# A change to a kernel

A Trainium2 kernel in raw Bass. Each change is traced through the code before it is run; then its result is given, and at the end why.

## The inputs

From the reference program:

~~~python
D_MODEL = 1024
BATCH = 1
SEQ = 256
DEPTH = 1
CHUNK = 64
RET_HEADS = 4
RET_HEAD_DIM = D_MODEL // 8
RET_WIDTH = RET_HEADS * RET_HEAD_DIM
POOL_WINDOWS = (2, 4, 8, 16)
POOL_GROUPS = len(POOL_WINDOWS)
POOL_GROUP_DIM = D_MODEL // 8
POOL_WIDTH = POOL_GROUPS * POOL_GROUP_DIM
MIX_WIDTH = RET_WIDTH + POOL_WIDTH
IN_WIDTH = 4 * RET_WIDTH + POOL_WIDTH
D_FF = ((8 * D_MODEL // 3 + 127) // 128) * 128
CONV_WIDTH = 3
ROPE_BASE = 10000.0
LN_EPS = 1e-5
RMS_EPS = 1e-6
DEEPNORM_ALPHA = (2.0 * DEPTH) ** 0.25
DEEPNORM_BETA = (8.0 * DEPTH) ** -0.25
Q_BLOCK = 128
HG_HEADS = 8
HG_DK = 128
HG_DV = D_MODEL // HG_HEADS
HG_KW = HG_HEADS * HG_DK
HG_VW = HG_HEADS * HG_DV
FOX_HEADS = 8
FOX_DH = 128
FOX_W = FOX_HEADS * FOX_DH
MEM_LEN = 256
MEM_HEADS = 4
MEM_DH = D_MODEL // MEM_HEADS
D_FF_2 = 2816
N_BRANCH = 2
EPS = 1e-6
IN_SPLITS = [HG_KW, HG_KW, HG_VW, HG_VW, FOX_W, FOX_W, FOX_W, FOX_HEADS, N_BRANCH * D_MODEL]
IN_COLS = sum(IN_SPLITS)
def setup_inputs(seed=0):
    out = dict(first_inputs(seed))
    for name, value in second_inputs(seed + 1).items():
        if name != "x":
            out[name + "_2"] = value
    return out
def setup_inputs(seed=0):
    import zlib
    import numpy as np
    out = dict(_drawn_inputs(seed))
    spreads = {}
    factors = {'conv_b': 8.0, 'b_gate_2': 8.0, 'ffn2_pre_g_2': 3.106, 'ffn2_post_g_2': 4.236}
    for name, (base, spread) in spreads.items():
        noise = np.random.default_rng([zlib.crc32(name.encode()), seed]).standard_normal(out[name].shape)
        drawn = base * np.exp(spread * noise) if base else spread * noise
        out[name] = __import__('jax').numpy.asarray(drawn.astype(out[name].dtype))
    for name, factor in factors.items():
        out[name] = (out[name] * factor).astype(out[name].dtype)
    return out
~~~

## The kernel

This version passes the check below. Parts that the changes do not touch are left out, as marked.

~~~python
from contextlib import ExitStack
import numpy as np
import concourse.bass as bass
from concourse import mybir
ALU = mybir.AluOpType
ACT = mybir.ActivationFunctionType
F32 = mybir.dt.float32
F32R = mybir.dt.float32r
BF16 = mybir.dt.bfloat16
U8 = mybir.dt.uint8
AX_X = mybir.AxisListType.X
P = 128
S = 256
TT = S // P
D = 1024
KC = D // P
NB = 512
# ... lines 18 to 21 left out
CHUNK = 64
WIDTHS = (2, 4, 8, 16)
HH = 8
HALF = HH // 2
# ... lines 26 to 28 left out
SLOTS = 6
# ... lines 30 to 48 left out
NORMS = ("ret0", "ret1", "ret2", "ret3", "ln1", "ln2", "ffn1_pre", "ffn1_post", "mix_pre", "hg",
         "mem_kv", "mix_post", "mem_pre", "mem_post", "ffn2_pre", "ffn2_post")
BLOCKS = (("win1", 5), ("wout1", 2), ("up1", FB), ("down1", 0), ("upA", FB), ("downA", 0),
          ("win2", 18), ("brA", 2), ("brB", 2), ("mk", 2), ("wout2", 2), ("mva", 1), ("mq", 2), ("mvb", 1), ("mo", 2),
          ("upB", FB), ("downB", 0))
WIN1 = (("q", 0), ("k", 512), ("p", 2048), ("v", 1024), ("g", 1536))
WIN2 = (("f", 1024), ("f", 1536), ("q", 0), ("q", 512), ("i", 2048), ("i", 2560),
        ("fq", 4096), ("fq", 4608), ("fk", 5120), ("fk", 5632), ("fv", 6144), ("fv", 6656),
        ("g", 3072), ("g", 3584), ("gate", 7176), ("gate", 7688), ("gate", 8200), ("gate", 8712))
# ... lines 58 to 63 stand in the diff
    HG_SLOT[8 + len(HG_STEPS) // 2 * _hf + _k].append(_n)
FOX_SLOT = {u: [] for u in range(36)}
# ... lines 66 to 77 left out
PAIR_START = {"mq": 1, "mvb": 1}
def pair_plan():
    out, used = {}, [0, 0]
    for name, k in BLOCKS:
        for j in range(TOKEN_UP1 if name == "up1" else k or 2):
            pair = (j + PAIR_START.get(name, 0)) % 2
# ... lines 84 to 91 stand in the diff
        n = len(order)
        bank = 4 + n % 4 if bank is None else bank
        order.append(key)
        out[key] = (n, bank, used[bank])
        used[bank] += 1
# ... lines 97 to 110 left out
    for tt in range(TT):
# ... lines 112 to 121 left out
    for u in range(36):
# ... lines 123 to 139 left out
        for n in FOX_SLOT[u]:
            if n < HH:
                use(("fs", n))
            if 1 <= n < HH + 1:
                use(("fp", n - 1))
            if n >= 2:
# ... lines 146 to 153 stand in the diff
    splits("f2")
    for j in range(FB):
        use(("hB", j), 4 + j % 2)
    return out
HALVES = {"wout1": (1, 0), "mo": (0, 1)}
HALF_ORDER = {"wout1": ((1, 1), (0, 1), (0, 0), (1, 0)), "mo": ((0, 0), (1, 0), (0, 1), (1, 1))}
UNIT = unit_starts()
PAIR = pair_plan()
AUX = aux_plan()
NS = {name: TT * n for n, name in enumerate(NORMS)}
NS["mix_half"] = NS["ret0"]
def build(nc, dram, out_dram):
    ctx = ExitStack()
    with ctx:
        nc_sem = {}
        def sem(name):
            if name not in nc_sem:
                nc_sem[name] = ctx.enter_context(nc.semaphore(name))
            return nc_sem[name]
        base = -(-nc.sbuf_base // 512) * 512
        top = nc.sbuf_top
        marks = {}
        def place(name, shape, dt, at):
            size = int(np.prod(shape[1:])) * {F32: 4, F32R: 4, BF16: 2, U8: 1}[dt]
            marks[name] = (at, at + size)
            assert base <= at and at + size <= top, (name, at, size, top)
            return nc.alloc_sbuf_tensor_at(name, shape, dt, offset=at)
        KB = 1024
        raw = place("raw", [P, SLOTS, 4 * NB], F32, base)
        rest = place("rest", [P, SLOTS, 4 * NB], F32R, base)
        high = place("high", [P, SLOTS, 4 * NB], F32R, base + 48 * KB)
        x = place("x", [P, TT, D], F32, base + 96 * KB)
        y = place("y", [P, TT, D], F32, base + 104 * KB)
        xt_high = place("xt_high", [P, KC, S], F32R, base + 112 * KB)
        xt_rest = place("xt_rest", [P, KC, S], F32R, base + 120 * KB)
        gains = place("gains", [P, GSLOTS, D], F32, base + 128 * KB)
        at = base + 140 * KB
        small = {}
        for name, shape, dt in (
# ... lines 193 to 199 left out
            at = -(-marks[name][1] // 32) * 32
# ... lines 201 to 204 left out
        sums, roots, recips = small["sums"], small["roots"], small["recips"]
        moments, meanvar, eps = small["moments"], small["meanvar"], small["eps"]
        area = -(-at // 256) * 256
        for name, shape, after in (("convw", [P, FC * 3], 0), ("convb", [P, FC], 288), ("pscale", [P, 4], 384),
                                   ("lbl", [P, 2, HH], 416), ("flb", [P, HH], 480), ("lb", [P, 4, HH], 512)):
# ... lines 210 to 212 left out
        junk_a = place("junk_a", [P, TT, D], F32, area)
# ... lines 214 to 270 left out
        junk_h = place("junk_h", [P, TT, D], F32, area + 38 * KB)
        at_high = place("at_high", [P, KC, S], F32R, area + 38 * KB)
        at_rest = place("at_rest", [P, KC, S], F32R, area + 16 * KB)
        fbias = place("fbias", [P, P + S], F32R, area + 62 * KB)
        junk_m = place("junk_m", [P, TT, NB], F32, area + 8 * KB)
# ... lines 276 to 290 stand in the diff
        unit_high, unit_rest, unit_used = sem("unit_high"), sem("unit_rest"), sem("unit_used")
        pair_taken = [sem(f"pair_taken{n}") for n in range(2)]
# ... lines 293 to 302 left out
        tile_done = sem("tile_done")
# ... lines 304 to 315 left out
        def x_at(name, tt, q=1):
            return x_count[name] - 2 * TT + 2 * tt + q + 1
        def normed_at(name, tt, q=1):
# ... lines 319 to 332 left out
        def taken(name, j):
            n, used = PAIR[name, j]
            return n, used + 1
# ... lines 336 to 341 left out
        def gain_of(u):
            for n, name in enumerate(("upA", "upB")):
                if UNIT[name] <= u < UNIT[name] + 2 * FB:
                    half = (u - UNIT[name]) % 2
                    return small["wgain"][:, n, 4 * half:4 * half + 4]
            return None
        PRODUCT_OF = {"ffn1_post": "downA", "mem_post": "mo", "ffn2_post": "downB"}
        TILE_SIGNALS = (("wout1", 2), ("down1", 3), ("downA", 3), ("wout2", 1), ("mo", 2), ("downB", 3))
        def product_at(name, tt, n):
            before = sum(k for other, k in TILE_SIGNALS[:[o for o, _ in TILE_SIGNALS].index(name)])
            if name == "wout2":
                return (tile_done, before + 1) if tt == 0 else (unit_used, filled(name, 1))
            if tt == 0:
                return tile_done, before + n + 1
            if n == 1:
                return unit_used, filled(name, 1)
            return (tile_done, before + 3) if name.startswith("down") else (unit_used, filled(name, 1) - 1)
# ... lines 359 to 464 left out
                pool.wait_ge(sem("level_ready"), n)
# ... lines 466 to 503 left out
        def _(pe):
# ... lines 505 to 524 left out
            def wait_pair(name, j):
                n, used = PAIR[name, j]
                if used:
                    pe.wait_ge(pair_taken[n], used)
            def half_block(name, j, half, th=xt_high, tr=xt_rest, between=None):
                if half == 0:
                    wait_pair(name, j)
                tiles = [chunk_products(name, j, half, tt, th, tr) for tt in range(TT)]
                unit(UNIT[name] + 2 * j + half, [tiles[tt][k] for k in range(4) for tt in range(TT)], between)
# ... lines 534 to 573 left out
            def full_block(name, j, th=xt_high, tr=xt_rest):
                half_block(name, j, 0, th, tr)
                half_block(name, j, 1, th, tr)
# ... lines 577 to 615 left out
            def wait_taken(*keys):
                for key in keys:
                    _, bank, used = AUX[key]
                    pe.wait_ge(aux_taken[bank], used + 1)
            def transposes(key, sources, then=None):
                out = aux(key)
                for n, src in enumerate(sources):
                    mm = pe.transpose(out[:, n * P:(n + 1) * P], src, ident[:, :])
                mm.then_inc(aux_done, 1)
# ... lines 625 to 821 left out
                pe.wait_ge(sem("level_ready"), n + 1)
# ... lines 823 to 841 left out
            def level_outputs(hf):
                wait_taken(*(("lv", hf, v, g) for v in (0, *LEVELS, 128) for g in range(1 if v else 2)))
                for tt in range(TT):
                    out = aux(("hgo", hf, tt))
                    for h in range(HALF):
# ... lines 847 to 850 left out
                        else:
                            pe.matmul(o, ha[:, 2, h, :], hi_[:, 0, c], start=True, stop=False)
                            mm = pe.matmul(o, ha[:, 0, h, :], hi_[:, 1, c], start=False, stop=True)
                    mm.then_inc(aux_done, 1)
            def fox(n):
                if n < HH:
# ... lines 857 to 860 left out
                    for tt in range(TT):
                        o = out[:, 0:P] if tt == 0 else out[:, P:P + S]
                        w = (tt + 1) * P
                        mm = pe.matmul(o, fqT[:, n, tt * P:(tt + 1) * P], fkT[:, n, 0:w], start=False, stop=(tt == TT - 1))
# ... lines 865 to 876 left out
            for u in range(36):
                j, half = divmod(u, 2)
# ... lines 879 to 887 left out
                if u == 7:
                    out = aux(("flog", 1))
                    pe.wait_ge(sem("flog_ready"), 2)
                    for tt in range(TT):
                        mm = pe.transpose(out[0:FROWS, tt * P:(tt + 1) * P], flogs[:, tt, :], ident[:, :])
                    mm.then_inc(aux_done, 1)
                if u >= 2 and half == 1 and WIN2[j - 1][0] in ("f", "q", "fq", "fk"):
                    n, count = taken("win2", j - 1)
                    pe.wait_ge(pair_taken[n], count)
# ... lines 897 to 918 left out
            full_block("brA", 0, at_high, at_rest)
            full_block("brA", 1, at_high, at_rest)
            pe.wait_ge(sem("fo_rest"), 4)
            full_block("brB", 0)
            token_groups("memn", lambda tt, c: mem[:, tt, c * P:(c + 1) * P],
# ... lines 924 to 956 stand in the diff
                transposes(("mp", h), [mp[h % 2][:, tt, t * P:(t + 1) * P] for t in range(TT) for tt in range(TT)])
            def mem_outputs(h):
                wait_taken(("mp", h))
                out = aux(("mo", h))
# ... lines 961 to 970 stand in the diff
            def last_heads():
                pe.wait_ge(pair_taken[PAIR["mvb", 0][0]], taken("mvb", 0)[1])
# ... lines 973 to 984 stand in the diff
            mem_scores(3)
            half_block("mvb", 0, 1, mt_high, mt_rest, lambda: mem_transposes(2))
            mem_transposes(3)
            wait_taken(("mo", 0), ("mo", 1))
            alternate("mo", 0, 0, last_heads)
            wait_pair("mo", 1)
            def before_mo(tt, k):
                if (tt, k) == (0, 1):
                    wait_taken(("mo", 2), ("mo", 3))
                if (tt, k) == (1, 2):
                    tile_transposes("f2", from_x, f2_ready, 0, (0,))
            by_tiles(UNIT["mo"] + 1, lambda tt: [(k, chunk_products("mo", (1, 0, 1)[k], int(k > 0), tt),
                                                  unit_used if tt else tile_done if k else None) for k in range(3)], before_mo)
# ... lines 998 to 1000 left out
        def _(act):
# ... lines 1002 to 1004 left out
            def step(ins):
                ins.then_inc(mine, 1)
                steps[0] += 1
            def settle():
                act.wait_ge(mine, steps[0])
            def split_to(n):
                while split[0] < min(n, UNIT["end"]):
                    u = split[0]
                    act.wait_ge(unit_landed[u % SLOTS], 32 * (u // SLOTS + (u % SLOTS > 1)))
                    if u >= SLOTS:
                        act.wait_ge(unit_used, u - SLOTS + 1)
                    c = slice(0, 4 * NB)
                    g = gain_of(u)
                    if g is None:
                        act.activation(high[:, u % SLOTS, c], raw[:, u % SLOTS, c], ACT.Copy).then_inc(unit_high, 1)
                    else:
                        for k in range(4):
                            c = slice(k * NB, (k + 1) * NB)
                            ins = act.activation(high[:, u % SLOTS, c], raw[:, u % SLOTS, c], ACT.Copy, scale=g[:, k:k + 1])
                            if k < 3:
                                step(ins)
                        ins.then_inc(unit_high, 1)
                    split[0] += 1
# ... lines 1028 to 1031 left out
            def group_to_high(key, dst):
                src = aux(key)
                if len(dst.shape) == 3:
                    src = src.rearrange("p (k n) -> p k n", k=dst.shape[1])
                act.activation(dst, src, ACT.Copy).then_inc(group_high, 1)
# ... lines 1037 to 1042 left out
            def take(key, dst, **how):
                _, bank, _ = AUX[key]
                src = aux(key)[:, 0:int(np.prod(dst.shape[1:]))]
                if len(dst.shape) == 3:
                    src = src.rearrange("p (k n) -> p k n", k=dst.shape[1])
                if len(dst.shape) == 4:
                    src = src.rearrange("p (k t n) -> p k t n", k=dst.shape[1], t=TT)
                act.activation(dst, src, ACT.Copy, **how).then_inc(aux_taken[bank], 1)
            def block_values(name, j):
                act.wait_ge(unit_used, filled(name, j))
                return pair_of[taken(name, j)[0]]
            def take_block(name, j, dst, func=ACT.Copy, **how):
                n, _ = taken(name, j)
                act.activation(dst, block_values(name, j), func, **how).then_inc(pair_taken[n], 1)
# ... lines 1057 to 1063 left out
            def square_tile(name, tt, src, junk):
                c = NS[name] + tt
                step(act.activation(junk, src, ACT.Square, scale=D ** -0.5, accum_out=sums[:, c:c + 1]))
                settle()
# ... lines 1068 to 1077 stand in the diff
                step(act.activation(partsum[:, 1, tt:tt + 1], partsum[:, 0, tt:tt + 1], ACT.Identity, bias=eps[:, 1:2]))
            def root_table():
                settle()
                step(act.activation(partsum[:, 0, :], eps[:, 0:2], ACT.Sqrt))
                settle()
            squared = [0]
            def square_half(tt, n, total):
                act.wait_ge(*product_at(PRODUCT_OF[total], tt, n))
                out = partsum[:, 0, tt:tt + 1] if n == 0 else sums[:, NS[total] + tt:NS[total] + tt + 1]
                act.activation(junk_s[:, n, :], pair_of[n][:, tt, :], ACT.Square, scale=D ** -0.5, accum_out=out)\
                    .then_inc(sem("squared"), 1)
                squared[0] += 1
            def post_norm(name, tt):
                act.wait_ge(sem("squared"), squared[0])
# ... lines 1092 to 1094 left out
                act.wait_ge(sem("squared"), squared[0])
                c = NS[name] + tt
                roots_of(sums[:, c:c + 1], name, tt, 1, partsum[:, 1, tt:tt + 1])
            def mix_post_norm(tt):
                act.wait_ge(*product_at("wout2", tt, 1))
# ... lines 1100 to 1107 left out
            act.dma_start(small["ident"][:, :], dram["c_ident"]).then_inc(ident_landed, 16)
# ... lines 1109 to 1144 left out
            for g in range(2):
                out = aux(("pooly", g))
                for c in range(2):
                    ins = act.activation(pooly[:, 2 * g + c, :], out[:, c * S:(c + 1) * S], ACT.Copy,
                                         scale=small["pscale"][:, 2 * g + c:2 * g + c + 1])
# ... lines 1150 to 1217 left out
                        act.wait_ge(sem("scales_ready"), scales[0])
# ... lines 1219 to 1246 left out
            def scaled(name, j, dst, func=ACT.Copy, factor="mix_pre", signal=None):
                values = block_values(name, j)
                for tt in range(TT):
                    c = NS[factor] + tt
                    ins = act.activation(dst[:, tt, :], values[:, tt, :], func, scale=recips[:, c:c + 1])
                    if tt == 0:
                        step(ins)
                ins.then_inc(signal or pair_taken[taken(name, j)[0]], 1)
            def fox_log_sigmoids():
# ... lines 1256 to 1258 left out
                act.activation(flabs[:, :, :], flabs[:, :, :], ACT.Exp, scale=-1.0).then_inc(sem("flog_exp"), 1)
                act.wait_ge(sem("flog_exp"), 1)
                act.activation(flabs[:, :, :], flabs[:, :, :], ACT.Ln, bias=1.0).then_inc(sem("flog_ln"), 1)
            def level_exp(n):
                hf, lv = HG_STEPS[n]
                if lv == 0:
                    return
                act.wait_ge(sem("level_diff"), n - hf)
                if lv == 128:
                    act.activation(he[:, 1, :, :], he[:, 1, :, :], ACT.Exp, scale=-1.0)
                    act.activation(he[:, 0, :, 0:CHUNK], hb[:, hf, 0, :, 0:CHUNK], ACT.Exp)
                    ins = act.activation(he[:, 0, :, CHUNK:P], he[:, 0, :, CHUNK:P], ACT.Exp)
                else:
                    keys, queries = key_tokens(he[:, :, :, :], HALF * P, lv), query_tokens(he[:, :, :, :], HALF * P, lv)
                    act.activation(keys, keys, ACT.Exp, scale=-1.0)
                    ins = act.activation(queries, query_tokens(hb[:, hf, :, :, :], HALF * P, lv) if lv == 64 else queries, ACT.Exp)
                ins.then_inc(sem("level_exp"), 1)
            for u in range(36):
                split_to(UNIT["win2"] + u + 5)
                j, half = divmod(u, 2)
                what = WIN2[j][0]
                c = slice((j % 2) * NB, (j % 2 + 1) * NB)
# ... lines 1281 to 1286 stand in the diff
                    act.wait_ge(sem("fcum_ready"), 1)
                    for c0, w in ((0, P), (P, S)):
                        act.activation(fbias[0:FROWS, c0:c0 + w], fcum[:, 0:w], ACT.Copy).then_inc(sem("fcum_high"), 1)
                if u == 5:
                    scaled("win2", j, stage[:, j % 2, :, :], ACT.Tanh, "mix_half", sem("q_tanh"))
                if half and j and WIN2[j - 1][0] in ("f", "q", "fq", "fk"):
# ... lines 1293 to 1296 left out
                    else:
                        for g in range(2):
                            if w == "q":
                                dst = hq[:, k, :, 2 * g:2 * g + 2, :].rearrange("p t k n -> p k t n")
                            else:
                                dst = (fqT if w == "fq" else fkT)[:, HALF * k + 2 * g:HALF * k + 2 * g + 2, :]
                            take((w + "T", 2 * k + g), dst, scale={"q": 0.5, "fq": P ** -0.5, "fk": 1.0}[w])
                if half:
                    if what == "f":
                        scaled("win2", j, stage[:, j % 2, :, :], ACT.Sigmoid)
                    elif what == "q":
                        if u != 5:
                            scaled("win2", j, stage[:, j % 2, :, :], ACT.Tanh, "mix_half", sem("q_tanh"))
                    elif what == "g":
                        act.wait_ge(sem("level_exp"), len(HG_STEPS) - 2)
                        scaled("win2", j, hg[:, :, c], ACT.Tanh, "mix_half", sem("g_tanh"))
# ... lines 1313 to 1318 left out
                    else:
                        g = j - 14
                        act.wait_ge(pair_taken[j % 2], taken("win2", j)[1])
                        d = gate[g // 2][:, :, c]
                        act.activation(d, d, ACT.Tanh, scale=0.5).then_inc(sem("gate_tanh"), 1)
# ... lines 1324 to 1330 stand in the diff
                            for key in (("hgo", a, b) for a in range(2) for b in range(TT)):
                                act.wait_ge(aux_taken[AUX[key][1]], AUX[key][2] + 1)
                            return ho[:, :, tt, :]
                        for tt in range(TT):
                            square_tile("hg", tt, src(tt), junk_h[:, tt, :].rearrange("p (n c) -> p n c", n=2))
# ... lines 1336 to 1352 left out
            act.wait_ge(unit_used, UNIT["brA"])
            for g in range(4):
# ... lines 1355 to 1357 left out
                act.activation(xt_high[:, k, :], fo[:, k, :], ACT.Copy).then_inc(sem("fo_high"), 1)
            split_to(UNIT["brB"] + 2)
            act.wait_ge(mem_landed, 16)
            for tt in range(TT):
                square_tile("mem_kv", tt, mem[:, tt, :], y[:, tt, :])
# ... lines 1363 to 1375 stand in the diff
                part_square(tt, junk_m[:, tt, :], y[:, tt, 0:NB])
            settle()
            for tt in range(TT):
                part_offset(tt)
            split_to(UNIT["mva"] + 2)
            mix_post_norm(0)
            split_to(UNIT["mq"] + 1)
# ... lines 1383 to 1419 stand in the diff
            exponentials(2)
# ... lines 1421 to 1427 stand in the diff
            head_high(3)
# ... lines 1429 to 1446 left out
        def _(vec):
            split, groups = [0], [0]
            mine = sem("vector_steps")
            steps = [0]
            def step(ins):
                ins.then_inc(mine, 1)
                steps[0] += 1
            def settle():
                vec.wait_ge(mine, steps[0])
            def split_to(n):
                while split[0] < min(n, UNIT["end"]):
                    u = split[0]
                    slot = u % SLOTS
                    c = slice(0, 4 * NB)
                    vec.wait_ge(unit_high, u + 1)
                    g = gain_of(u)
                    if g is None:
                        vec.tensor_tensor(rest[:, slot, c], raw[:, slot, c], high[:, slot, c].bitcast(F32),
                                          ALU.subtract).then_inc(unit_rest, 1)
                    else:
                        for q in range(4):
                            c = slice(q * NB, (q + 1) * NB)
                            ins = vec.scalar_tensor_tensor(rest[:, slot, c], raw[:, slot, c], g[:, q:q + 1],
                                                           high[:, slot, c].bitcast(F32), ALU.mult, ALU.subtract)
                            if q < 3:
                                step(ins)
                        ins.then_inc(unit_rest, 1)
                    split[0] += 1
# ... lines 1475 to 1480 left out
            def group_to_rest(key, dst_high, dst_rest):
                _, bank, _ = AUX[key]
                groups[0] += 1
                vec.wait_ge(group_high, groups[0])
                src = ps[:, bank, :].rearrange("p (k n) -> p k n", k=dst_high.shape[1])
                vec.tensor_tensor(dst_rest, src, dst_high.bitcast(F32), ALU.subtract).then_inc(aux_taken[bank], 1)
            def tile_groups(name, tt, th=xt_high, tr=xt_rest, halves_=(0, 1)):
                for q in halves_:
                    at = (slice(None), slice(4 * q, 4 * q + 4), slice(tt * P, (tt + 1) * P))
# ... lines 1490 to 1493 left out
            def block_values(name, j):
                vec.wait_ge(unit_used, filled(name, j))
                return pair_of[taken(name, j)[0]]
            def took_block(name, j, ins):
                ins.then_inc(pair_taken[taken(name, j)[0]], 1)
# ... lines 1499 to 1511 left out
            def gained(name, after, tt, q):
                c, g = halves_of[q], gain(name)
                vec.wait_ge(x_ready, x_at(after, tt, q))
                vec.tensor_tensor(y[:, tt, c], x[:, tt, c], g[:, c], ALU.mult).then_inc(normed, 1)
            squared = [0]
# ... lines 1517 to 1531 stand in the diff
                        gained(following, name, tt, n)
            def mix_post_norm(tt):
                r, g = recip_roots("mix_post", tt), gain("mix_post")
                for n, c in enumerate(halves_of):
# ... lines 1536 to 1538 left out
                    else:
# ... lines 1540 to 1543 left out
                        else:
                            ins.then_inc(pair_taken[n], 1)
                            vec.wait_ge(pair_taken[n], PAIR["wout2", n][1] + 1)
# ... lines 1547 to 1558 left out
            def half_stats(product, tt, n):
                c = slice(n * NB, (n + 1) * NB)
                vec.wait_ge(*product_at(product, tt, n))
# ... lines 1562 to 1699 left out
                vec.reciprocal(recips[:, c:c + TT], roots[:, c:c + TT]).then_inc(sem("scales_ready"), 1)
                scales[0] += 1
                vec.wait_ge(sem("scales_ready"), scales[0])
# ... lines 1703 to 1756 left out
                              0.5, None, ALU.mult).then_inc(sem("scales_ready"), 1)
# ... lines 1758 to 1765 left out
                vec.wait_ge(sem("level_exp"), n - hf)
# ... lines 1767 to 1779 left out
                ins.then_inc(sem("level_ready"), 1)
            def place_scores(n):
# ... lines 1782 to 1820 left out
            for u in range(36):
                for n in HG_SLOT[u]:
# ... lines 1823 to 1826 left out
                            vec.wait_ge(aux_taken[AUX[key][1]], AUX[key][2] + 1)
                    elif n != 1:
# ... lines 1829 to 1834 stand in the diff
                        vec.tensor_tensor(flogs[:, :, c0:c0 + HH], flabs[:, :, :], flmin[:, :, :], ALU.subtract)\
                            .then_inc(sem("flog_ready"), 1)
                if u == 7:
# ... lines 1838 to 1850 left out
                    vec.sem_inc(sem("fcum_ready"), 1)
# ... lines 1852 to 1860 left out
                            ins = vec.tensor_reduce(small["negmax"][:, n, tt:tt + 1], src[:, c0:c1], AX_X, ALU.max, negate=True)
                            ins.then_inc(sem("fox_max"), 1)
                j, half = divmod(u, 2)
# ... lines 1864 to 1868 left out
                if half and j and WIN2[j - 1][0] == "f":
# ... lines 1870 to 1897 left out
                    settle()
                    step(vec.tensor_copy(b[:, :, 0], total))
                    settle()
                    vec.tensor_tensor(b[:, :, 1:CHUNK], b[:, :, 1:CHUNK], total.unsqueeze(2).to_broadcast([P, rows, CHUNK - 1]), ALU.add)\
                        .then_inc(sem("hb_ready"), 1)
# ... lines 1903 to 1908 stand in the diff
                    if lv == 128:
                        for tt in range(TT):
                            took(("hgo", hf, tt), vec.tensor_copy(ho[:, hf, tt, :], aux(("hgo", hf, tt))))
                        if hf == 0:
                            vec.memset(ha[:, :, :, :], 0.0).then_inc(sem("level_ready"), 1)
                if half:
# ... lines 1915 to 1920 left out
                    elif what == "gate":
                        g = (j - 14) // 2
                        bias, values = gain(f"gate{g}")[:, c], block_values("win2", j)
# ... lines 1924 to 1930 left out
                if u == 5:
                    vec.memset(ha[:, :, :, :], 0.0).then_inc(sem("level_ready"), 1)
# ... lines 1933 to 1954 left out
                if u in OA_SLOT:
                    tt, q = divmod(OA_SLOT[u], 2)
                    at = (slice(None), slice(4 * q, 4 * q + 4), slice(tt * P, (tt + 1) * P))
# ... lines 1958 to 1981 left out
            for j in range(2):
                c = slice(j * NB, (j + 1) * NB)
                d = gate[1][:, :, c]
                took_block("brB", j, vec.tensor_tensor(d, d, block_values("brB", j), ALU.mult))
                vec.wait_ge(pair_taken[j], taken("brB", j)[1])
                vec.tensor_tensor(y[:, :, c], gate[0][:, :, c], d, ALU.add).then_inc(sem("y2_ready"), 1)
                if j == 0:
# ... lines 1989 to 1995 stand in the diff
            mix_post_norm(0)
            split_to(UNIT["mq"] + 1)
            mix_post_norm(1)
            token_groups("mpre")
            split_to(UNIT["mq"] + 2)
            for tt in range(TT):
                recip_roots("mem_pre", tt)
            c = NS["mem_pre"]
# ... lines 2004 to 2014 stand in the diff
                sums_ = small["expsum"][:, h, :]
                step(vec.reciprocal(sums_, sums_))
# ... lines 2017 to 2022 stand in the diff
            maxima(1)
# ... lines 2024 to 2029 stand in the diff
            maxima(2)
            maxima(3)
# ... lines 2032 to 2037 stand in the diff
            split_to(UNIT["upB"] + 2)
# ... lines 2039 to 2051 left out
def constants():
# ... lines 2053 to 2055 left out
    at = tok.reshape(TT, P)
# ... lines 2057 to 2099 left out
    for name, src in _VECTORS.items():
# ... lines 2101 to 2119 left out
~~~

## The check

Each version is built for the chip and then run in the instruction-level simulator with its race detector on. The run must end, and the outputs must be finite and agree with the reference within bounds. A version can fail by a data race, a semaphore race, a deadlock, NaN or inf, wrong values, a read of memory that it has not written, or a refusal by the build. The simulator fills memory that was never written with NaN and refuses most reads of bytes that still belong to an earlier tile.

## Change 1, to the kernel above

~~~diff
--- before.py
+++ after.py
@@ -58,6 +58,7 @@
 FLOGIT = 7168
 FROWS = 32 + HH
 HG_STEPS = tuple((hf, lv) for hf in range(2) for lv in (0, *LEVELS, 128))
+EARLY_LEVEL = (0, 128)
 HG_SLOT = {u: [] for u in range(36)}
 for _n, _step in enumerate(HG_STEPS):
     _hf, _k = divmod(_n, len(HG_STEPS) // 2)
@@ -84,8 +85,7 @@
             out[name, j] = (pair, used[pair])
             used[pair] += 1
     return out
-MEM_ORDER = (("mqT", 0), ("mqT", 1), ("ms", 0), ("ms", 1), ("mp", 0), ("mp", 1), ("mqT", 2), ("mqT", 3),
-             ("mo", 0), ("mo", 1), ("ms", 2), ("ms", 3), ("mp", 2), ("mp", 3), ("mo", 2), ("mo", 3))
+MEM_ORDER = (("ms", 0), ("ms", 1), ("mp", 0), ("mp", 1), ("mo", 0), ("mo", 1), ("ms", 2), ("ms", 3), ("mp", 2), ("mp", 3), ("mo", 2), ("mo", 3))
 def aux_plan():
     order, out, used = [], {}, [0] * 8
     def use(key, bank=None):
@@ -146,8 +146,6 @@
                 use(("fo", n - 2))
     splits("memn")
     splits("y2")
-    for g in range(4):
-        use(("mkT", g))
     splits("mpre")
     for key in MEM_ORDER:
         use(key)
@@ -276,15 +274,19 @@
         mem = place("mem", [P, TT, D], F32, area + 54 * KB)
         mt_high = place("mt_high", [P, KC, S], F32R, area + 38 * KB)
         mt_rest = place("mt_rest", [P, KC, S], F32R, area + 16 * KB)
-        kstage = place("kstage", [P, TT, D], F32, area)
-        mkT = place("mkT", [P, KC, S], F32, area + 46 * KB)
-        mv = place("mv", [P, TT, D], F32, area + 8 * KB)
-        qstage = place("qstage", [P, TT, D], F32, area + 24 * KB)
-        mqT = place("mqT", [P, KC, S], F32, area + 54 * KB)
+        mk_high = place("mk_high", [P, KC, S], F32R, area + 46 * KB)
+        mk_rest = place("mk_rest", [P, KC, S], F32R, area)
+        mq_high = place("mq_high", [P, KC, S], F32R, area + 54 * KB)
+        mq_rest = place("mq_rest", [P, KC, S], F32R, area + 24 * KB)
+        junk_q = place("junk_q", [P, TT, D], F32, area + 24 * KB)
+        mv_high = place("mv_high", [P, TT, D], F32R, area + 8 * KB)
+        mv_rest = place("mv_rest", [P, TT, D], F32R, base + 104 * KB)
         mp = [place("mp0", [P, TT, S], F32, area + 32 * KB),
               place("mp1", [P, TT, S], F32, area + 62 * KB)]
-        mpT = [place("mpT0", [P, TT, TT * S // 2], F32, area + 34 * KB),
-               place("mpT1", [P, TT, TT * S // 2], F32, area + 24 * KB)]
+        mpT_high = [place("mpT_high0", [P, TT, S], F32R, area + 34 * KB),
+                    place("mpT_high1", [P, TT, S], F32R, area + 36 * KB)]
+        mpT_rest = [place("mpT_rest0", [P, TT, S], F32R, area + 32 * KB),
+                    place("mpT_rest1", [P, TT, S], F32R, area + 62 * KB)]
         ps = ctx.enter_context(nc.psum_tensor("ps", [P, 8, NB], F32))
         pair_of = [ps[:, 2 * n:2 * n + 2, :] for n in range(2)]
         unit_landed = [sem(f"unit_landed{n}") for n in range(SLOTS)]
@@ -924,33 +926,52 @@
                          lambda tt, q: pe.wait_ge(sem("mem_normed"), tt + 1))
             full_block("brB", 1)
             wait_taken(*(("memn", g) for g in range(4)))
-            full_block("mk", 0, mt_high, mt_rest)
+            def feature_half(name, j, half, th, tr, between=None):
+                if half == 0:
+                    wait_pair(name, j)
+                u = UNIT[name] + 2 * j + half
+                slot, pair = u % SLOTS, pair_of[PAIR[name, j][0]]
+                pe.wait_ge(unit_rest, u + 1)
+                for k in range(4):
+                    if between and k == 2:
+                        between()
+                    xh, xr = th[:, 4 * half + k, :], tr[:, 4 * half + k, :]
+                    for c in range(4):
+                        at = k * NB + c * P
+                        wh, wr = high[:, slot, at:at + P], rest[:, slot, at:at + P]
+                        out = pair[:, c // 2, (c % 2) * S:(c % 2 + 1) * S]
+                        pe.matmul(out, wh, xh, start=(half == 0 and k == 0 and c % 2 == 0), stop=False, skip_group_check=True)
+                        pe.matmul(out, wr, xh, start=False, stop=False, skip_group_check=True)
+                        mm = pe.matmul(out, wh, xr, start=False, stop=(half == 1 and k == 3 and c % 2 == 1), skip_group_check=True)
+                mm.then_inc(unit_used, 1)
+            def split_products(out, stationary, moving, start, stop):
+                (sh, sr), (mh, mr) = stationary, moving
+                pe.matmul(out, sh, mh, start=start, stop=False)
+                pe.matmul(out, sh, mr, start=False, stop=False)
+                return pe.matmul(out, sr, mh, start=False, stop=stop)
+            for half in range(2):
+                feature_half("mk", 0, half, mt_high, mt_rest)
             token_groups("y2", from_y, lambda tt, q: pe.wait_ge(sem("y2_ready"), 2))
-            full_block("mk", 1, mt_high, mt_rest)
+            for half in range(2):
+                feature_half("mk", 1, half, mt_high, mt_rest)
             wait_taken(*(("y2", g) for g in range(4)))
             full_block("wout2", 0)
-            pe.wait_ge(pair_taken[0], taken("mk", 0)[1])
-            pe.wait_ge(pair_taken[1], taken("mk", 1)[1])
-            for g in range(4):
-                transposes(("mkT", g), [kstage[:, tt, c * P:(c + 1) * P] for c in (2 * g, 2 * g + 1) for tt in range(TT)])
             last_block("wout2", 1)
             def mpre_ready(tt, q):
                 pe.wait_ge(normed, normed_at("mem_pre", tt, q))
             half_block("mva", 0, 0, mt_high, mt_rest)
             tile_transposes("mpre", from_y, mpre_ready, 0)
             half_block("mva", 0, 1, mt_high, mt_rest, lambda: tile_transposes("mpre", from_y, mpre_ready, 1))
-            def mem_query_transposes(j):
-                n, count = taken("mq", j)
+            def mem_scores(h):
+                n, count = taken("mq", h // 2)
                 pe.wait_ge(pair_taken[n], count)
-                for g in (2 * j, 2 * j + 1):
-                    transposes(("mqT", g), [qstage[:, tt, c * P:(c + 1) * P] for c in (2 * g, 2 * g + 1) for tt in range(TT)])
-            def mem_scores(h):
-                wait_taken(("mqT", h))
                 out = aux(("ms", h))
                 for tt in range(TT):
+                    t = slice(tt * P, (tt + 1) * P)
                     for c in range(2):
-                        mm = pe.matmul(out[:, tt * S:(tt + 1) * S], mqT[:, 2 * h + c, tt * P:(tt + 1) * P],
-                                       mkT[:, 2 * h + c, :], start=(c == 0), stop=(c == 1))
+                        k = 2 * h + c
+                        mm = split_products(out[:, tt * S:(tt + 1) * S], (mq_high[:, k, t], mq_rest[:, k, t]),
+                                            (mk_high[:, k, :], mk_rest[:, k, :]), c == 0, c == 1)
                 mm.then_inc(aux_done, 1)
             def mem_transposes(h):
                 pe.wait_ge(sem("mem_scaled"), h + 1)
@@ -961,10 +982,10 @@
                 for c in range(2):
                     d = slice(h * S + c * P, h * S + (c + 1) * P)
                     for t in range(TT):
-                        mm = pe.matmul(out[:, c * S:(c + 1) * S], mv[:, t, d], mpT[h % 2][:, t, :], start=(t == 0), stop=(t == TT - 1))
+                        mm = split_products(out[:, c * S:(c + 1) * S], (mv_high[:, t, d], mv_rest[:, t, d]),
+                                            (mpT_high[h % 2][:, t, :], mpT_rest[h % 2][:, t, :]), t == 0, t == TT - 1)
                 mm.then_inc(aux_done, 1)
             def first_heads():
-                mem_query_transposes(1)
                 pe.wait_ge(pair_taken[PAIR["mva", 0][0]], taken("mva", 0)[1])
                 mem_outputs(0)
                 mem_outputs(1)
@@ -973,12 +994,14 @@
                 mem_outputs(2)
                 mem_outputs(3)
             wait_taken(*(("mpre", g) for g in range(4)))
-            full_block("mq", 0)
-            half_block("mq", 1, 0, between=lambda: mem_query_transposes(0))
-            wait_taken(*(("mkT", g) for g in range(4)))
+            for half in range(2):
+                feature_half("mq", 0, half, xt_high, xt_rest)
+            feature_half("mq", 1, 0, xt_high, xt_rest)
+            for j in range(2):
+                pe.wait_ge(pair_taken[PAIR["mk", j][0]], taken("mk", j)[1])
             mem_scores(0)
             mem_scores(1)
-            half_block("mq", 1, 1, between=lambda: mem_transposes(0))
+            feature_half("mq", 1, 1, xt_high, xt_rest, lambda: mem_transposes(0))
             mem_transposes(1)
             half_block("mvb", 0, 0, mt_high, mt_rest, first_heads)
             mem_scores(2)
@@ -1068,10 +1091,10 @@
                 roots_of(sums[:, c:c + 1], name, tt, 1, eps[:, 1:2])
             def wait_x(after, tt):
                 act.wait_ge(x_ready, x_at(after, tt))
-            def late_pre_norm(name, after):
+            def late_pre_norm(name, after, junk=junk_a):
                 for tt in range(TT):
                     wait_x(after, tt)
-                    square_tile(name, tt, x[:, tt, :], junk_a[:, tt, :])
+                    square_tile(name, tt, x[:, tt, :], junk[:, tt, :])
             def part_square(tt, junk, src):
                 step(act.activation(junk, src, ACT.Square, scale=D ** -0.5, accum_out=partsum[:, 0, tt:tt + 1]))
             def part_offset(tt):
@@ -1281,6 +1304,8 @@
                 if u == 0:
                     scales[0] += 1
                     act.wait_ge(sem("scales_ready"), scales[0])
+                if EARLY_LEVEL in [HG_STEPS[n + 1] for n in HG_SLOT[u] if n + 1 < len(HG_STEPS)]:
+                    level_exp(HG_STEPS.index(EARLY_LEVEL))
                 if u == 4:
                     fox_log_sigmoids()
                 if u == 8:
@@ -1324,7 +1349,7 @@
                 for n in HG_SLOT[u]:
                     if n == 0:
                         level_exp(1)
-                    elif n + 1 < len(HG_STEPS):
+                    elif n + 1 < len(HG_STEPS) and HG_STEPS[n + 1] != EARLY_LEVEL:
                         level_exp(n + 1)
                     if n == len(HG_STEPS) - 1:
                         def src(tt):
@@ -1363,13 +1388,17 @@
             split_to(UNIT["brB"] + 4)
             token_groups("memn", mt_high)
             split_to(UNIT["mk"] + 4)
-            take_block("mk", 0, kstage[:, :, 0:NB])
+            def feature_high(name, j, dst):
+                values = block_values(name, j)
+                for b in range(2):
+                    k = 4 * j + 2 * b
+                    act.activation(dst[:, k:k + 2, :], values[:, b, :].rearrange("p (k n) -> p k n", k=2), ACT.Copy)\
+                        .then_inc(sem("feature_high"), 1)
+            feature_high("mk", 0, mk_high)
             token_groups("y2")
             split_to(UNIT["wout2"] + 2)
-            take_block("mk", 1, kstage[:, :, NB:D])
+            feature_high("mk", 1, mk_high)
             split_to(UNIT["wout2"] + 4)
-            for g in range(4):
-                take(("mkT", g), mkT[:, 2 * g:2 * g + 2, :])
             act.wait_ge(pair_taken[0], taken("wout2", 0)[1])
             root_table()
             for tt in range(TT):
@@ -1383,37 +1412,35 @@
             mix_post_norm(1)
             split_to(UNIT["mq"] + 2)
             token_groups("mpre")
-            late_pre_norm("mem_pre", "mix_post")
+            late_pre_norm("mem_pre", "mix_post", junk_q)
             split_to(UNIT["mq"] + 4)
-            take_block("mva", 0, mv[:, :, 0:NB])
+            def value_high(name, c):
+                act.activation(mv_high[:, :, c:c + NB], block_values(name, 0), ACT.Copy).then_inc(sem("value_high"), 1)
+            value_high("mva", 0)
             split_to(UNIT["mvb"] + 2)
             scales[0] += 1
             act.wait_ge(sem("scales_ready"), scales[0])
-            scaled("mq", 0, qstage[:, :, 0:NB], factor="mem_pre")
+            feature_high("mq", 0, mq_high)
             def exponentials(h):
                 act.wait_ge(sem("mem_max"), h + 1)
                 _, bank, _ = AUX["ms", h]
                 out = aux(("ms", h))
                 for tt in range(TT):
-                    ins = act.activation(mp[h % 2][:, tt, :], out[:, tt * S:(tt + 1) * S], ACT.Exp,
+                    c = NS["mem_pre"] + tt
+                    ins = act.activation(mp[h % 2][:, tt, :], out[:, tt * S:(tt + 1) * S], ACT.Exp, scale=recips[:, c:c + 1],
                                          bias=small["negmax"][:, h, tt:tt + 1], accum_out=small["expsum"][:, h, tt:tt + 1])
                 ins.then_inc(aux_taken[bank], 1)
             def exp_transposes(h):
-                take(("mp", h), mpT[h % 2][:, :, :].rearrange("p t s -> p (t s)"))
-            def query_transposes(j):
-                for g in (2 * j, 2 * j + 1):
-                    take(("mqT", g), mqT[:, 2 * g:2 * g + 2, :])
+                group_to_high(("mp", h), mpT_high[h % 2][:, :, :])
             def head_high(h):
                 group_to_high(("mo", h), xt_high[:, 2 * h:2 * h + 2, :])
-            query_transposes(0)
             split_to(UNIT["mo"] + 1)
             exponentials(0)
             exponentials(1)
             split_to(UNIT["mo"] + 2)
             exp_transposes(0)
-            scaled("mq", 1, qstage[:, :, NB:D], factor="mem_pre")
+            feature_high("mq", 1, mq_high)
             exp_transposes(1)
-            query_transposes(1)
             head_high(0)
             head_high(1)
             split_to(UNIT["mo"] + 3)
@@ -1421,7 +1448,7 @@
             exponentials(3)
             split_to(UNIT["mo"] + 4)
             exp_transposes(2)
-            take_block("mvb", 0, mv[:, :, NB:D])
+            value_high("mvb", NB)
             exp_transposes(3)
             split_to(UNIT["upB"] + 1)
             head_high(2)
@@ -1517,15 +1544,21 @@
             def half_scaled(name, scale, tt, n):
                 c, g = halves_of[n], gain(name)
                 squared[0] += 1
-                vec.wait_ge(sem("squared"), squared[0])
-                step(vec.scalar_tensor_tensor(y[:, tt, c], pair_of[n][:, tt, :], scale, g[:, c], ALU.mult, ALU.mult))
+                if name == "ffn2_post":
+                    vec.wait_ge(*product_at("downB", tt, n))
+                else:
+                    vec.wait_ge(sem("squared"), squared[0])
+                ins = vec.scalar_tensor_tensor(y[:, tt, c], pair_of[n][:, tt, :], scale, g[:, c], ALU.mult, ALU.mult)
+                if tt == 0 or name == "ffn2_post":
+                    step(ins)
+                else:
+                    ins.then_inc(pair_taken[n], 1)
             def post_norm(name, scale, tt, following=None):
                 half_scaled(name, scale, tt, 1)
                 r = recip_roots(name, tt)
-                if tt == 1:
-                    for n in range(2):
-                        vec.sem_inc(pair_taken[n], 1)
                 for n, c in enumerate(halves_of):
+                    if tt == 1 and name != "ffn2_post":
+                        vec.wait_ge(pair_taken[n], PAIR[PRODUCT_OF[name], n][1] + 1)
                     vec.scalar_tensor_tensor(x[:, tt, c], y[:, tt, c], r, x[:, tt, c], ALU.mult, ALU.add)\
                         .then_inc(x_ready, 1)
                     if following:
@@ -1829,6 +1862,8 @@
                         apply_decays(n)
                     if n == 0:
                         apply_decays(1)
+                        vec.wait_ge(sem("level_ready"), n + 1)
+                        place_scores(0)
                 if u == 5:
                     vec.wait_ge(sem("flog_ln"), 1)
                     for c0 in (0, FROWS - HH):
@@ -1903,6 +1938,8 @@
                     vec.wait_ge(sem("hb_ready"), k + 1)
                 for n in HG_SLOT[u]:
                     hf, lv = HG_STEPS[n]
+                    if n == 0:
+                        continue
                     if lv == 0:
                         vec.wait_ge(sem("level_ready"), n + 1)
                     place_scores(n)
@@ -1989,7 +2026,22 @@
                     token_groups("memn", mt_high, mt_rest)
                     split_to(UNIT["mk"] + 2)
             split_to(UNIT["mk"] + 4)
+            features, kept = [0], [0]
+            def feature_rest(name, j, dst_high, dst_rest):
+                values = block_values(name, j)
+                for b in range(2):
+                    k = slice(4 * j + 2 * b, 4 * j + 2 * b + 2)
+                    features[0] += 1
+                    vec.wait_ge(sem("feature_high"), features[0])
+                    ins = vec.tensor_tensor(dst_rest[:, k, :], values[:, b, :].rearrange("p (k n) -> p k n", k=2),
+                                            dst_high[:, k, :].bitcast(F32), ALU.subtract)
+                    if b == 0:
+                        step(ins)
+                took_block(name, j, ins)
+            feature_rest("mk", 0, mk_high, mk_rest)
             token_groups("y2")
+            split_to(UNIT["wout2"] + 2)
+            feature_rest("mk", 1, mk_high, mk_rest)
             split_to(UNIT["wout2"] + 4)
             took_block("wout2", 0, vec.tensor_copy(y[:, :, 0:NB], block_values("wout2", 0)))
             split_to(UNIT["mva"] + 2)
@@ -2004,11 +2056,22 @@
             vec.tensor_scalar(recips[:, c:c + TT], recips[:, c:c + TT], S ** -0.5, None, ALU.mult).then_inc(sem("scales_ready"), 1)
             scales[0] += 1
             split_to(UNIT["mq"] + 4)
+            def value_rest(name, c):
+                kept[0] += 1
+                vec.wait_ge(sem("value_high"), kept[0])
+                took_block(name, 0, vec.tensor_tensor(mv_rest[:, :, c:c + NB], block_values(name, 0),
+                                                      mv_high[:, :, c:c + NB].bitcast(F32), ALU.subtract))
+            value_rest("mva", 0)
             split_to(UNIT["mvb"] + 2)
+            feature_rest("mq", 0, mq_high, mq_rest)
             split_to(UNIT["mo"] + 1)
+            vec.wait_ge(sem("scales_ready"), scales[0])
             def maxima(h):
                 src = aux(("ms", h)).rearrange("p (t s) -> p t s", t=TT)
-                vec.tensor_reduce(small["negmax"][:, h, :], src, AX_X, ALU.max, negate=True).then_inc(sem("mem_max"), 1)
+                top = small["negmax"][:, h, :]
+                step(vec.tensor_reduce(top, src, AX_X, ALU.max, negate=True))
+                settle()
+                vec.tensor_tensor(top, top, recips[:, NS["mem_pre"]:NS["mem_pre"] + TT], ALU.mult).then_inc(sem("mem_max"), 1)
             def normalise(h):
                 _, bank, used = AUX["ms", h]
                 vec.wait_ge(aux_taken[bank], used + 1)
@@ -2017,6 +2080,8 @@
                 settle()
                 p = mp[h % 2][:, :, :]
                 vec.tensor_tensor(p, p, sums_.unsqueeze(2).to_broadcast([P, TT, S]), ALU.mult).then_inc(sem("mem_scaled"), 1)
+            def probability_rest(h):
+                group_to_rest(("mp", h), mpT_high[h % 2][:, :, :], mpT_rest[h % 2][:, :, :])
             def head_rest(h):
                 group_to_rest(("mo", h), xt_high[:, 2 * h:2 * h + 2, :], xt_rest[:, 2 * h:2 * h + 2, :])
             maxima(0)
@@ -2024,6 +2089,9 @@
             normalise(0)
             normalise(1)
             split_to(UNIT["mo"] + 2)
+            probability_rest(0)
+            feature_rest("mq", 1, mq_high, mq_rest)
+            probability_rest(1)
             head_rest(0)
             head_rest(1)
             split_to(UNIT["mo"] + 3)
@@ -2032,6 +2100,9 @@
             normalise(2)
             normalise(3)
             split_to(UNIT["mo"] + 4)
+            probability_rest(2)
+            value_rest("mvb", NB)
+            probability_rest(3)
             split_to(UNIT["upB"] + 1)
             head_rest(2)
             head_rest(3)
~~~

### Trace

1. The diff, in order.
- `EARLY_LEVEL = (0, 128)`: names one level step.
- `MEM_ORDER` loses the four `mqT` keys and `aux_plan` loses four `mkT` keys, so aux banks 4..7 are renumbered.
- Placements: mk, mq, mv and mpT become F32R high/rest pairs. `mv_rest` is at base+104 KB, `junk_q` at area+24 KB.
- PE: `feature_half`, `split_products`, new `mem_scores` and `mem_outputs`, no query or key transposes.
- ACT: `late_pre_norm` takes a junk buffer, `level_exp` for `EARLY_LEVEL` moves up, plus `feature_high`, `value_high` and a scale in Exp.
- Vector: `half_scaled`/`post_norm` signals change, `place_scores(0)` moves up, plus `feature_rest`, `value_rest`, `probability_rest` and a scaled maximum.

2. Bytes. `[P, 8, 256]` and `[P, 2, 1024]` F32R are 8 KiB and `[P, 2, 256]` is 2 KiB. From area, in KiB: mk_rest 0-8, mv_high 8-16, mt_rest 16-24, mq_rest 24-32, mp0 and mpT_rest0 32-34, mpT_high0 34-36, mpT_high1 36-38, mt_high 38-46, mk_high 46-54, mq_high 54-62, mp1 and mpT_rest1 62-64. Deliberate aliases include mp/mpT_rest, `junk_q`/mq_rest and y/mv_rest. Nothing ends above the old 64 KiB.

3. Feature products. Chunk `4*half+k` of `xt` meets weights at `k*NB + c*P`. Each product contracts 128 partitions and gives 128 features by 256 tokens at `pair[:, c//2, (c%2)*S...]`. At half 0, k 0: c=0 starts bank 0, c=1 has start False, c=2 starts bank 1, c=3 has start False. The Trainium skill (PSUM) states that a first matmul clears the written bits of the whole bank, so c=1 overwrites its columns and later products add. Half 1, k 3, c 3 is the last. Row index `4*j + c` matches `dst[:, k:k+2]` with k=4j+2b. The three split terms and the F32R operands match the existing form, and the width of 256 is inside one bank.

4. Could the ACT read and the vector read in this new path share a bank? `feature_high` increments once per b, and b selects a bank. The vector engine waits for count 2j+b+1 (for mq 2j+b+5) before it reads that bank, while ACT moves to the other bank. `value_rest` waits for the whole `value_high`. Both are ordered.

5. Counts. `feature_high` runs mk0 (1,2), mk1 (3,4), mq0 (5,6), mq1 (7,8), and vector order is the same. Group order on ACT is mp0, mp1, mo0, mo1, mp2, mp3, mo2, mo3, with the same order on vector. `aux_taken` for mp moves from ACT's take to `group_to_rest`, still one per key.

6. Bank order after mpre, with relative banks: ms0 b0, ms1 b1, mp0 b2, mp1 b3, mo0 b0, mo1 b1, ms2 b2, ms3 b3, mp2 b0, mp3 b1, mo2 b2, mo3 b3. PE issues scores 0,1, transposes 0,1, outputs 0,1, scores 2,3, transposes 2,3, outputs 2,3. The order agrees with `aux_done`.

7. Deadlock around mk and wout2. Pairs: mk0 0, mk1 1, wout2 0 and 1, mva 0, mq0 1, mq1 0, mvb 1, mo 0 and 1. `wout2,0` needs mk0 taken, and `feature_rest("mk", 0)` precedes the vector y2 groups. `wout2,1` needs mk1 taken. Vector does that after `split_to(UNIT["wout2"] + 2)`, which is enough for PE to finish wout2,0. With six slots, unit mk+7 needs `unit_used` at mk+2, reached by then.

8. Deadlock around mq. mq1 half 0 needs mva taken, now by `value_rest("mva", 0)` after split mq+4. That split needs only units before mq. Unit mvb+1 = mq+5 needs `unit_used` mq, and mo = mq+6 needs mq+1; both are reached before `mem_scores(0)`. mo+1 needs mq+2, which mq0 gives. `feature_rest("mq", 1)` waits for mq1's last unit, which waits inside for `mem_scaled` 1, given earlier by `normalise(0)`. mvb half 0 needs mq0 taken, and `first_heads` needs mp0 and mp1 taken. No cycle.

9. Is mp0 rewritten while PE reads mpT_rest0? `exponentials(2)` waits for `mem_max` 3, hence for ms2's matmuls. These are issued after `mem_outputs(0)`, and the skill's tensor engine page states that matmuls complete in program order. In the other direction, `probability_rest(0)` waits on `group_high`, which follows the mp0 transposes. Head 3 is alike.

10. Is y still needed when mv_rest lands there? `value_rest("mva")` follows vector's mpre groups, so all y transposes are finished. The next y writer is `half_scaled("mem_post")`, behind `squared`, behind a mo tile signal issued after `last_heads`. All mv_rest reads are finished by then. The riskiest alias closes.

11. Does mk_rest survive the mem_pre squares? `junk_a` starts at area and would destroy it, but the call now passes `junk_q`. Those bytes become mq_rest only after `feature_high`, which ACT issues after those squares. What occupied 46-54 KiB when mk_high is first written, now earlier than mkT was, is in left-out lines.

12. Values. Scores are unscaled. Exp takes `scale=recips` per query partition and bias −max·recips, with recips already times 1/16 and positive. `maxima` settles between reduce and multiply, after `scales_ready`. ACT has waited for the same count. The softmax is unchanged.

13. `half_scaled`/`post_norm`. At tt=1 each half now increments its own `pair_taken[n]`, once per pair as before. Each waits first on `squared`, so ACT's read of that half is over. The later wait for `PAIR[...][1] + 1` covers the y read. For tt=0 the `step` stays.

14. For `ffn2_post`, vector waits on `product_at("downB", tt, n)`, the same point `square_half` waits on for its totals. Both then read bank `2n+tt`. These are two reads, so no data changes and no byte has an unordered write. The skill's PSUM page says that on hardware even reads of one bank by two engines collide. Whether ACT squares this norm by that function is in left-out lines, and whether the simulator counts read against read is not shown. This stays an open risk.

15. Level moves. `level_exp` for (0,128) is issued once, at the head of the same u where it was issued later, and the later branch excludes it. It still waits on `level_diff`. `place_scores(0)` is called once, since the later loop continues on n=0, and it waits for `level_ready` 1. Its order against PE's hidden waits in that u cannot be read here.

16. Weighing. The printed memory path closes on every alias, count and slot. The riskiest new access in it is mv_rest over y, closed by the vector mpre groups and the mo tile signal. Remaining risks are the shared bank read in `ffn2_post`, then the hidden schedule around `place_scores(0)`, then the earlier bytes under mk_high. None is shown to fail, so a pass is expected, with a bank conflict the likeliest alternative.

Verdict before the run: it passes the check (chance of passing: 64 in 100).

### Result

The version failed with a data race.

~~~text
PsumBankConflict: PSUM bank conflict (core 0): Activation READ(ps) and the earlier DVE READ(ps) both use PSUM bank 0, partitions 0-31, and nothing orders them: the earlier instruction is DVE instruction #889 and engine Activation is only synchronized with DVE instructions through #888.
Prior Instruction I-10079 : DVE TensorScalarPtr wait:S[tile_done]>=12 out=[dt.float32@y_53_set:[[2048, 128], [1, 512]]] in=[dt.float32@ps_set:[[4096, 128], [1, 512]], 0.5, dt.float32@gains_56_set+1024:[[3072, 128], [1, 512]]] op0=AluOpType.mult reverse0=False op1=AluOpType.mult reverse1=False apply_transpose=False is_tensor_scalar_addr=False is_scalar_tensor_tensor=True is_tensor_tensor_scan=False negate_second_output=False  update:S[vector_steps]++1
Current Instruction I-8435 : ACT Activation wait:S[tile_done]>=12 out=[dt.float32@junk_s_78_set:[[1024, 128], [1, 512]], dt.float32@eps_67_set+2:[[6, 128], [1, 1]]] in=[dt.float32@ps_set:[[4096, 128], [1, 512]], 0, 0.03125, 0] func=ActivationFunctionType.Square  update:S[squared]++1
~~~

## Trying a fix

Step 14 found this fault. DVE #889 is `half_scaled` for `ffn2_post`, ACT's Square is `square_half`; both wait only `tile_done>=12`, the first downB signal (11+1), and read bank 0. Restoring the `squared` wait orders them; the changed branch is the fault.

~~~diff
--- before.py
+++ after.py
@@ -1545,8 +1545,5 @@
                 c, g = halves_of[n], gain(name)
                 squared[0] += 1
-                if name == "ffn2_post":
-                    vec.wait_ge(*product_at("downB", tt, n))
-                else:
-                    vec.wait_ge(sem("squared"), squared[0])
+                vec.wait_ge(sem("squared"), squared[0])
                 ins = vec.scalar_tensor_tensor(y[:, tt, c], pair_of[n][:, tt, :], scale, g[:, c], ALU.mult, ALU.mult)
                 if tt == 0 or name == "ffn2_post":
~~~

Each `ffn2_post` half is now read by the vector engine only after ACT's square of that half, as in the passing kernel, for all four halves. The count needs no change, since `squared[0]` was still incremented. Wait 12 belongs to the last block, so most of the changed code has already run without a report. What remains is the tail: its unchanged `step` signals and the skipped `pair_taken` increments, which likely have no waiter, and then the values. Chance of passing: 91 in 100.

The patched version passed the check.

The run confirms that restoring the wait on `squared` ends the conflict and that the outputs agree with the reference; the patched version was not run on a chip. The patch cures the fault. It gives up only the overlap of the vector scaling with ACT's square of the same `ffn2_post` half. The omitted `pair_taken` increments stay out. That they have no waiter was a guess at left-out lines, and the pass bears it out in the simulator.

## Why change 1 failed

The deciding rule is that two engines may not use one PSUM bank and quadrant at once, two reads included. The simulator's check applies it, and the PSUM page of the Trainium skill states it. Before the change, `half_scaled` waited for ACT's square of the same half.

A chip is at risk too. The page measured a ScalarE read beside a VectorE read of one bank and quadrant as `PSUM_COLLISION`, with mostly wrong data for colliding readers. This kernel was not run on a chip.

The trace in hindsight. Step 14 found the exact pair and bank `2n+tt`, then left it as an "open risk". It said "These are two reads, so no data changes". That is false by the PSUM page, which says colliding reads mostly return wrong data and which counts reads against reads.

The step also left open whether ACT squares this norm through `square_half`. The printed code points there. `PRODUCT_OF` maps `ffn2_post` to `downB`, and `square_half` looks its product up in that table. The vector side still counts `squared[0] += 1` for this norm, and before the change it waited for that count.

Step 13 said each half "waits first on `squared`", which in the failing version holds only for norms other than `ffn2_post`. Its statement that each half increments `pair_taken[n]` at tt=1, "once per pair as before", also fails for `ffn2_post`: there the change calls `step(ins)` and drops the increment. The patched version restores the wait, still drops the increment, and passes. Step 16 forecast a pass, although it ranked this conflict as the likeliest failure. The recounted pairs, slots and units of steps 6 to 9 agree with the printed code.

To carry over. When a change replaces a wait on another engine's read of a PSUM bank by a wait on the matmul that filled it, check that some other wait still orders the two reads. Here both engines were released by the same signal, and nothing else ordered them. Two unordered reads of one bank and quadrant by ScalarE and VectorE are already a conflict.
